# A change to a kernel

A Trainium2 kernel in raw Bass. Each change is traced through the code before it is run; then its result is given, and at the end why.

## The inputs

From the reference program:

~~~python
D_MODEL = 1024
BATCH = 1
SEQ = 256
DEPTH = 2
N_A_LAYERS = DEPTH // 2
N_B_LAYERS = DEPTH - N_A_LAYERS
POOL_WINDOWS = (2, 4, 8, 16)
N_POOL_GROUPS = len(POOL_WINDOWS)
POOL_GROUP = D_MODEL // N_POOL_GROUPS
HEAD_DIM = 64
N_HEADS = D_MODEL // HEAD_DIM
MOBA_BLOCK = 256
MOBA_TOPK = 3
Q_BLOCK = 128
NUM_BUCKETS = 32
MAX_DISTANCE = 128
D_FF = -(-8 * D_MODEL // (3 * 256)) * 256
EPS = 1e-6
DEPTH_2 = 1
CTX_LEN = 256
GRID_W = 64
HG_HEADS = 4
HG_DK = 128
HG_DV = 128
HG_KEY_WIDTH = HG_HEADS * HG_DK
HG_WIDTH = HG_HEADS * HG_DV
HG_CHUNK = 16
CM_CHUNK = 128
CM_GROUPS = 4
CM_WIDTH = 512
CM_GROUP_DIM = CM_WIDTH // CM_GROUPS
ROWS_PER_CHUNK = CM_CHUNK // GRID_W
SPLIT_IDX = (HG_KEY_WIDTH, 2 * HG_KEY_WIDTH, 3 * HG_KEY_WIDTH, 3 * HG_KEY_WIDTH + HG_WIDTH,
             3 * HG_KEY_WIDTH + 2 * HG_WIDTH, 3 * HG_KEY_WIDTH + 2 * HG_WIDTH + 2 * CM_WIDTH)
D_IN = 3 * HG_KEY_WIDTH + 2 * HG_WIDTH + 2 * CM_WIDTH + 2 * D_MODEL
N_EXPERTS = 64
TOP_K = 8
def setup_inputs(seed=0):
    out = dict(first_inputs(seed))
    for name, value in second_inputs(seed + 1).items():
        if name != "x":
            out[name + "_2"] = value
    return out
def setup_inputs(seed=0):
    import zlib
    import numpy as np
    out = dict(_drawn_inputs(seed))
    spreads = {}
    factors = {'ctx_2': 4.952,
     'c_ctx_2': 5.013,
     'g_post_ffn_2': 4.032,
     'lb_logits_2': 6.733,
     'g_hgrn_out_2': 2.775,
     'cm_ln_b_2': 5.651}
    for name, (base, spread) in spreads.items():
        noise = np.random.default_rng([zlib.crc32(name.encode()), seed]).standard_normal(out[name].shape)
        drawn = base * np.exp(spread * noise) if base else spread * noise
        out[name] = jnp.asarray(drawn.astype(out[name].dtype))
    for name, factor in factors.items():
        out[name] = (out[name] * factor).astype(out[name].dtype)
    return out
~~~

## The kernel

This version passes the check below. Parts that the changes do not touch are left out, as marked.

~~~python
import math
from contextlib import ExitStack, contextmanager
import numpy as np
import concourse.bass as bass
from concourse import mybir
P = 128
T = 256
NT = T // P
D = 1024
KD = D // P
D_FF = 2816
HID = 256
# ... lines 13 to 16 left out
HEADS = 16
# ... lines 18 to 31 left out
FEAT = {}
# ... lines 33 to 35 left out
    FEAT[_name] = (_at, _at + _n)
# ... lines 37 to 94 left out
    def add(self, name, k=1):
        self.n[name] = self.n.get(name, 0) + k
# ... lines 97 to 107 left out
def program(nc, stream, x, ctx, feat, rows, consts, pool_c, causal_c, buckets_c, rel_bias, w_router, w_spatial, out):
# ... lines 109 to 112 left out
    with es:
# ... lines 114 to 134 left out
        pool_m, pool_s, oneh, rb, rv, _ = place(
# ... lines 136 to 141 left out
        h2_hi, h2_lo, _ = place(att_end, ("h2_hi", [P, KD, T], f32r), ("h2_lo", [P, KD, T], f32r))
        ada_out, end = place(att_end, ("ada_out", [4, 6 * D]))
        bias, _ = place(size - 4 * HEADS * T, ("bias", [P, HEADS, T]))
        assert end <= size - 4 * HEADS * T
        fin_g, _ = place(unit_end, ("fin_g", [P, D]))
        tail = (size - 4 * (2 * 512 + 2 * D + NT * MOE_UNITS) - 64) // 32 * 32
        s0, gt1, gt2, comb, _ = place(
# ... lines 149 to 158 left out
        zf_c, _ = place(o_dir_at, ("zf_c", [P, 2, NT, 512]))
        zv_c, _ = place(ki_at, ("zv_c", [P, NT, 512]))
# ... lines 161 to 163 left out
        sgl, u_tok, vl, ga, gb, g_hi, g_lo, ln_g, ln_b, wst, sq, st8, st8b, mean, end = place(
# ... lines 165 to 169 left out
        (wr, wr_hi, wr_lo, br, sc, sel, best, gsc, gm8, gkeep, gkeep2, t64, wsum, _) = place(
            unit_end, ("wr", [P, KD, EXPERTS]), ("wr_hi", [P, KD, EXPERTS], f32r), ("wr_lo", [P, KD, EXPERTS], f32r),
            ("br", [P, EXPERTS]), ("sc", [P, NT, EXPERTS]), ("sel", [P, NT, EXPERTS]), ("best", [P, NT, 8, 8]),
            ("gsc", [P, NT, 8]), ("gm8", [P, NT, 8]), ("gkeep", [P, NT, 8]), ("gkeep2", [P, NT, 8]),
            ("t64", [P, NT, EXPERTS]), ("wsum", [P, NT]))
        ps = es.enter_context(nc.psum_tensor("ps", [P, 8, 512], f32))
# ... lines 176 to 195 left out
        hi_ready, lo_ready, piece_used = sem("hi_ready"), sem("lo_ready"), sem("piece_used")
        g_free = sem("g_free")
        x_ready, rms_ready, xn_ready = sem("x_ready"), sem("rms_ready"), sem("xn_ready")
        t_done, h_hi, h_lo = sem("t_done"), sem("h_hi"), sem("h_lo")
        silu_ready, act_ready, act_t, act_hi = sem("silu_ready"), sem("act_ready"), sem("act_t"), sem("act_hi")
        dve_step, act_step = sem("dve_step"), sem("act_step")
# ... lines 202 to 217 left out
        (sc_e, sc_t, sc_x, sc_m, sc_at, sc_ats, sc_r, sc_kh, sc_kk, sc_u, sc_o, sc_end, sc_flip, sc_sum) = (
            sem(n) for n in ("sc_e", "sc_t", "sc_x", "sc_m", "sc_at", "sc_ats", "sc_r", "sc_kh", "sc_kk", "sc_u",
                             "sc_o", "sc_end", "sc_flip", "sc_sum"))
        silu_g, gelu_r, gate_r = sem("silu_g"), sem("gelu_r"), sem("gate_r")
        (m_ms, m_rms, m_a, m_at, m_ahi, m_alo, m_v, m_z, m_b, m_bt, m_bhi, m_blo) = (
            sem(n) for n in ("m_ms", "m_rms", "m_a", "m_at", "m_ahi", "m_alo", "m_v", "m_z", "m_b", "m_bt", "m_bhi",
# ... lines 224 to 237 left out
        def _(sp):
# ... lines 239 to 245 left out
            sp.dma_start(ft[:, :], feat).then_inc(in_first, 16)
# ... lines 247 to 261 left out
        def _(pool):
# ... lines 263 to 288 left out
            nc.gpsimd.tensor_tensor(lbr[:, :, 0, :], lbr[:, :, 0, :], lbr[:, :, 1, :], ALU.subtract).then_inc(lb_diff, 1)
            pool.wait_ge(gate_ready, 1)
            for g, dst in enumerate((gt1, gt2)):
                nc.gpsimd.tensor_tensor(dst[:, :], dst[:, :], gate_rows[:, g, :], ALU.add).then_inc(pool_step, 1)
                pool.wait_ge(pool_step, g + 1)
                nc.gpsimd.tensor_tensor(dst[:, :], dst[:, :], gate_rows[:, 2 + g, :], ALU.mult).then_inc(gates_done, 1)
            pool.wait_ge(cx_ready, 2)
            nc.gpsimd.memset(ats[:, :, :], 0.0).then_inc(ats_zero, 1)
            pool.wait_ge(sc_sum, 2)
            row(ln_g[:, :], "ln_g").then_inc(in_merge, 16)
            row(ln_b[:, :], "ln_b").then_inc(in_merge, 16)
            pool.dma_start(wst[:, :, :].rearrange("p g q -> p (g q)"), w_spatial).then_inc(in_merge, 16)
# ... lines 301 to 304 left out
        def _(pe):
# ... lines 306 to 313 left out
            def done(last):
                last.then_inc(piece_used, 1)
# ... lines 316 to 318 left out
            def tok(k, t):
                return (slice(None), k, slice(t * P, (t + 1) * P))
            def free_fill():
                if pos.i is not None or pos.n.get("fill", 0) >= 2:
                    pe.wait_ge(g_free, pos("fill", -1))
            def chunk(hi, lo, kts=tuple(range(KD)), banks=None, waits=True):
                if banks is None:
                    free_fill()
                    b = pos.n.get("fill", 0) % 2
                    banks = (2 * b, 2 * b + 1)
                    pos.add("fill")
                for j in range(len(kts) // 2):
                    slot = piece()
                    for jj in range(2):
                        k = kts[2 * j + jj]
                        if waits:
                            wait_h(k)
                        for t in range(NT):
                            c = slice(jj * 512, (jj + 1) * 512)
                            last = three(ps[:, banks[t], :], hi[tok(k, t)], lo[tok(k, t)], w_hi[:, slot, c],
                                         w_lo[:, slot, c], k == kts[0], k == kts[-1])
                    done(last)
            def chunk_t(hi, lo):
                free_fill()
                b = pos.n["fill"] % 2
                pos.add("fill")
                for j in range(KD // 2):
                    slot = piece()
                    for jj in range(2):
                        k = 2 * j + jj
                        wait_h(k)
                        for m in range(4):
                            c = slice(jj * 512 + m * P, jj * 512 + (m + 1) * P)
                            o = ps[:, 2 * b + m // 2, (m % 2) * T:(m % 2 + 1) * T]
                            start = k == 0 and m % 2 == 0
                            pe.matmul(o, w_hi[:, slot, c], hi[:, k, :], start=start, stop=False, skip_group_check=True)
                            pe.matmul(o, w_lo[:, slot, c], hi[:, k, :], start=False, stop=False, skip_group_check=True)
# ... lines 356 to 372 stand in the diff
                b = pos.n["fill"] % 2
                slot = piece()
                for jj in range(2):
                    k = 2 * j + jj
                    for t in range(NT):
                        c = slice(jj * 512, (jj + 1) * 512)
                        last = three(ps[:, 2 * b + t, :], x_hi[tok(k, t)], x_lo[tok(k, t)], w_hi[:, slot, c],
                                     w_lo[:, slot, c], k == 0, k == KD - 1)
                done(last)
                if j == 3:
                    pos.add("fill")
            def unit_t(b):
                pe.wait_ge(act_ready, pos("act", 2))
                pos.add("act", 2)
                for j in range(2):
                    for t in range(NT):
                        last = pe.transpose(ps[:, 2 * b, j * T + t * P:j * T + (t + 1) * P],
                                            a_tok[:, t, j * P:(j + 1) * P], ident)
                last.then_inc(act_t, 1)
            def down(fills, stop=False):
                for j in range(2):
                    slot = piece()
                    pe.wait_ge(g_free, pos("fill", -fills))
                    for t in range(NT):
                        for h in range(2):
                            c = slice(h * 512, (h + 1) * 512)
# ... lines 399 to 401 left out
            def unit_step():
                for j in range(3):
                    gu(j)
                unit_t((pos.n["fill"] - 1) % 2)
                gu(3)
                down(1)
            def units(loops, peeled):
# ... lines 409 to 412 left out
                for b in range(4):
                    pe.matmul(ps[:, 4 + b, :], zero[:, :], x_hi[:, 0:2, :].rearrange("p k t -> p (k t)"),
                              start=True, stop=False, skip_group_check=True)
                for _ in range(peeled):
                    unit_step()
                with pos.loop(pe, loops, UNITS_PER | {"h": 0, "xn": 0}):
                    for _ in range(2):
                        unit_step()
                unit_t((pos.n["fill"] - 1) % 2)
# ... lines 422 to 424 left out
            pm0 = pool_m[:, 0:4 * T].rearrange("p (w t) -> p w t", w=4)
            pm1 = pool_m[:, 4 * T:].rearrange("p (w t) -> p w t", w=4)
            pe.wait_ge(xn_ready, 2)
            for j in range(4):
                for kk in range(2):
                    k = 2 * j + kk
                    o = ps[:, 4 + j, kk * T:(kk + 1) * T]
                    pe.matmul(o, xn[:, 0, k * P:(k + 1) * P], pm0[:, j, :], start=True, stop=False)
# ... lines 433 to 436 left out
            for j in range(2):
                slot = piece()
                for g in range(2):
                    grp = 2 * j + g
                    for kk in range(2):
                        wait_h(2 * grp + kk)
# ... lines 443 to 465 left out
            pe.wait_ge(g_free, pos("fill"))
# ... lines 467 to 505 left out
            def modulation(c):
                if c:
                    pe.wait_ge(ada_copied, c)
                for k in range(KD):
                    if k % 2 == 0:
                        slot = piece()
                    cols = slice((k % 2) * 512, (k % 2 + 1) * 512)
# ... lines 513 to 538 left out
            for c in range(2):
                chunk(x_hi, x_lo, banks=(4 + c, 6 + c), waits=False)
# ... lines 541 to 568 left out
            for _ in range(2):
                chunk(x_hi, x_lo)
            pe.wait_ge(g_free, pos("fill"))
            pe.wait_ge(cx_ready, 2)
            for r, (src, at) in enumerate(((xn, 1), (zv, 1), (zq, 2))):
                if at == 2:
                    pe.wait_ge(silu_g, 1)
                for t in range(NT):
                    s_ = xn[:, t, 0:512] if r == 0 else src[:, 0, t, :]
# ... lines 578 to 580 left out
            for g in range(4):
# ... lines 582 to 593 left out
                for h in range(GLA_HEADS):
                    c = slice(h * P, (h + 1) * P)
# ... lines 596 to 602 left out
                for h in range(GLA_HEADS):
# ... lines 604 to 606 left out
                    for lev, half in enumerate((CHUNK, 2 * CHUNK, 4 * CHUNK), 1):
# ... lines 608 to 612 left out
                if a == 0:
                    pe.wait_ge(sc_kk, d + 1)
                    for h in range(GLA_HEADS):
                        c = slice(h * P, (h + 1) * P)
                        last = pe.matmul(ps[:, 3, c], kh[:, c], zv[:, d, 0, c], start=True, stop=True)
                    last.then_inc(sc_u, 1)
                pe.wait_ge(sc_ats, g + 1)
                for h in range(GLA_HEADS):
                    c = slice(h * P, (h + 1) * P)
                    pe.matmul(ps[:, 4, c], ats[:, h, :], zv[:, d, a, c], start=True, stop=False)
                    state = s0[:, d, c] if a == 0 else s1[:, h, :]
                    last = pe.matmul(ps[:, 4, c], qp[:, h, :], state, start=False, stop=True)
                last.then_inc(sc_o, 1)
            pe.wait_ge(sc_end, 4)
            for t in range(NT):
# ... lines 628 to 663 stand in the diff
                chunk(x_hi, x_lo, banks=(4 + c, 6 + c), waits=False)
            pos.add("h", 8)
            norm_t()
            pe.wait_ge(r_w, 2)
            for k in range(KD):
                wait_h(k)
            for t in range(NT):
                for k in range(KD):
                    last = three(ps[:, t, 0:EXPERTS], x_hi[tok(k, t)], x_lo[tok(k, t)], wr_hi[:, k, :],
                                 wr_lo[:, k, :], k == 0, k == KD - 1)
# ... lines 674 to 677 left out
        def _(act):
            pos = Pos()
            def step(ins):
                ins.then_inc(act_step, 1)
                pos.add("step")
                act.wait_ge(act_step, pos("step"))
            def prep(k):
                for _ in range(k):
# ... lines 686 to 693 left out
                    if pos.i is not None or n >= RING:
                        act.wait_ge(piece_used, pos("piece", 1 - RING))
                    nc.scalar.activation(w_hi[:, n % RING, :], raw[:, n % RAW, :], ACT.Copy).then_inc(hi_ready, 1)
                    pos.add("piece")
            def ahead():
                prep(min(pos.n.get("pe", 0) + RING, N_PIECES) - pos.n.get("piece", 0))
            def root(parts, version=None, div=D):
                for t in range(NT):
                    if version is not None:
                        act.wait_ge(x_ready, version - 1 + t)
                    step(nc.scalar.activation(xn[:, t, :], parts[t], ACT.Square, accum_out=ss[:, t:t + 1]))
                nc.scalar.activation(rms[:, :], ss[:, :], ACT.Sqrt, scale=1.0 / div, bias=eps[:, :]).then_inc(
                    rms_ready, 1)
            def norm_hi(targets):
                for n, (dst, gain, shift) in enumerate(targets):
                    for j in range(4):
# ... lines 710 to 713 left out
                        for k in (2 * j, 2 * j + 1):
                            src = ps[:, 4 + j, (k % 2) * T:(k % 2 + 1) * T]
                            if gain is None:
                                ins = nc.scalar.activation(dst[:, k, :], src, ACT.Copy)
                            elif shift is None:
                                ins = nc.scalar.activation(dst[:, k, :], src, ACT.Copy, scale=gain[:, k:k + 1])
                            else:
                                ins = nc.scalar.activation(dst[:, k, :], src, ACT.Identity, scale=gain[:, k:k + 1],
                                                           bias=shift[:, k:k + 1])
                            ins.then_inc(h_hi, 1)
                    pos.add("h", 8)
                pos.add("t_done", 4)
            def unit_silu(b):
                act.wait_ge(piece_used, pos("pe"))
                if pos.i is not None or pos.n.get("act", 0) > 0:
                    act.wait_ge(act_ready, pos("act"))
                for t in range(NT):
                    nc.scalar.activation(sg[:, t, :], ps[:, 2 * b + t, 0:HID], ACT.Silu).then_inc(silu_ready, 1)
                pos.add("act", 2)
            def unit_hi(b):
                act.wait_ge(act_t, pos("t", 1))
                pos.add("t")
                nc.scalar.activation(a_hi[:, :, :], ps[:, 2 * b, :].rearrange("p (j t) -> p j t", j=2),
                                     ACT.Copy).then_inc(act_hi, 1)
# ... lines 738 to 759 left out
            def gates(zf, d, z):
                act.wait_ge(g_free, Z0 + z)
                step(nc.scalar.activation(zk[:, d, :, :], zf[:, d, :, :], ACT.Sigmoid, scale=-1.0))
                nc.scalar.activation(zf[:, d, :, :], zf[:, d, :, :], ACT.Sigmoid).then_inc(sig_ready, 1)
# ... lines 764 to 776 left out
            nc.scalar.activation(csil[:, :, :].rearrange("p k c -> p (k c)"), vec("c"), ACT.Silu).then_inc(c_silu, 1)
# ... lines 778 to 781 left out
            def after_chunks(k):
                for _ in range(k):
                    pos.add("pe", 4)
                    ahead()
# ... lines 786 to 795 left out
            for b in range(4):
# ... lines 797 to 801 left out
                nc.scalar.activation(pt0[:, :, :], ps[:, base + 1:base + 3, :].rearrange("p a (h q) -> p (a h) q", h=2),
                                     ACT.Copy).then_inc(pt0_ready, 1)
                if b < 3:
                    exps(b + 1)
                after_chunks(1)
                act.wait_ge(pv_done, b + 1)
                nc.scalar.activation(x_hi[:, 2 * b:2 * b + 2, :],
                                     ps[:, 6, :].rearrange("p (k t) -> p k t", k=2), ACT.Copy).then_inc(o_hi, 1)
                after_chunks(1)
            after_chunks(2)
            root([x_tok[:, t, :] for t in range(NT)], XR_WO)
            norm_hi([(x_hi, vec("norm_ffn1"), None)])
# ... lines 814 to 816 left out
            ahead()
            norm_hi([(x_hi, gains[:, 1, :], mod[:, :, 1])])
# ... lines 819 to 821 left out
            nc.scalar.activation(lb[:, :, :], lbr[:, :, 0, :], ACT.Sigmoid).then_inc(lb_ready, 1)
            after_chunks(1)
            root([x_tok[:, t, :] for t in range(NT)], XR_FIN)
            after_chunks(1)
# ... lines 826 to 829 left out
            after_chunks(1)
            norm_hi([(x_hi, gains[:, 0, :], mod[:, :, 0])])
            after_chunks(1)
# ... lines 833 to 836 left out
            after_chunks(3)
            gates(zf, 0, 7)
            nc.scalar.activation(zq[:, 0, :, :], zq[:, 0, :, :], ACT.Silu).then_inc(silu_g, 1)
            log(zf, 0, 3)
            act.wait_ge(flip_ready, 1)
            step(nc.scalar.activation(zk[:, 1, :, :], zf[:, 1, :, :], ACT.Sigmoid, scale=-1.0))
            nc.scalar.activation(zf[:, 1, :, :], zf[:, 1, :, :], ACT.Sigmoid).then_inc(sig_ready, 1)
            log(zf, 1, 4)
            for g in range(4):
# ... lines 846 to 848 left out
                for h in range(GLA_HEADS):
                    act.wait_ge(sc_e, 5 * g + h + 1)
                    nc.scalar.activation(ex[:, :, h, :], ps[:, 2 + h, :].rearrange("p (l t) -> p l t", l=4),
                                         ACT.Exp).then_inc(sc_x, 1)
                    nc.scalar.activation(ki[:, h, :], ps[:, 2 + h, 0:P], ACT.Exp, scale=-1.0).then_inc(sc_x, 1)
                act.wait_ge(sc_e, 5 * g + 5)
                nc.scalar.activation(qp[:, :, :], ps[:, 6, :].rearrange("p (h t) -> p h t", h=4),
                                     ACT.Exp).then_inc(sc_x, 1)
                if a == 0:
# ... lines 858 to 883 stand in the diff
            norm_hi([(x_hi, None, None)])
            for _ in range(2):
                pos.add("pe", 4)
                ahead()
            act.wait_ge(piece_used, pos("pe"))
            root([ps[:, 4 + 2 * t:6 + 2 * t, :].rearrange("p a b -> p (a b)") for t in range(NT)])
            root([x_tok[:, t, :] for t in range(NT)], XR_MIX)
            norm_hi([(x_hi, gains[:, 2, :], mod[:, 24:, 0])])
            act.wait_ge(r_mm, 1)
            nc.scalar.activation(sc[:, :, :], ps[:, 0:2, 0:EXPERTS], ACT.Sigmoid).then_inc(r_sig, 1)
            units(32, 0)
            act.wait_ge(piece_used, pos("pe"))
            root([ps[:, 4 + 2 * t:6 + 2 * t, :].rearrange("p a b -> p (a b)") for t in range(NT)])
        @block.vector
        def _(dve):
            pos = Pos()
            def step(ins):
                ins.then_inc(dve_step, 1)
                pos.add("step")
                dve.wait_ge(dve_step, pos("step"))
            def prep(k):
                for _ in range(k):
                    n = pos.n.get("piece", 0)
                    dve.wait_ge(hi_ready, pos("piece", 1))
                    nc.vector.tensor_tensor(w_lo[:, n % RING, :], raw[:, n % RAW, :],
                                            w_hi[:, n % RING, :].bitcast(f32), ALU.subtract).then_inc(lo_ready, 1)
                    pos.add("piece")
            def ahead():
                prep(min(pos.n.get("pe", 0) + RING, N_PIECES) - pos.n.get("piece", 0))
# ... lines 913 to 916 left out
            def norm_x(src):
                inverse()
                for t in range(NT):
                    nc.vector.tensor_scalar(xn[:, t, :], src[:, t, :], rstd[:, t:t + 1], None,
                                            ALU.mult).then_inc(xn_ready, 1)
            def norm_lo(targets):
                for dst_hi, dst, gain, shift in targets:
                    for k in range(KD):
                        dve.wait_ge(h_hi, pos("h", 2 * (k // 2) + 2))
                        src = ps[:, 4 + k // 2, (k % 2) * T:(k % 2 + 1) * T]
                        high = dst_hi[:, k, :].bitcast(f32)
                        if gain is None:
                            ins = nc.vector.tensor_tensor(dst[:, k, :], src, high, ALU.subtract)
                        elif shift is None:
                            ins = nc.vector.scalar_tensor_tensor(dst[:, k, :], src, gain[:, k:k + 1], high, ALU.mult,
                                                                 ALU.subtract)
                        else:
                            tmp = xn[:, 0, 0:T]
                            if k:
                                dve.wait_ge(h_lo, pos("h", k))
                            step(nc.vector.tensor_scalar(tmp, src, gain[:, k:k + 1], shift[:, k:k + 1], ALU.mult,
                                                         ALU.add))
                            ins = nc.vector.tensor_tensor(dst[:, k, :], tmp, high, ALU.subtract)
                        ins.then_inc(h_lo, 1)
                    pos.add("h", 8)
            def wide(t):
                return ps[:, 4 + 2 * t:6 + 2 * t, :].rearrange("p a b -> p (a b)")
            def add_residual():
                dve.wait_ge(piece_used, pos("pe"))
                for t in range(NT):
                    nc.vector.tensor_tensor(x_tok[:, t, :], x_tok[:, t, :], wide(t), ALU.add).then_inc(x_ready, 1)
            def unit_act(b, weight):
                for t in range(NT):
                    dve.wait_ge(silu_ready, pos("act", t + 1))
                    up = ps[:, 2 * b + t, HID:2 * HID]
                    if weight is None:
                        ins = nc.vector.tensor_tensor(a_tok[:, t, :], sg[:, t, :], up, ALU.mult)
                    else:
                        ins = nc.vector.scalar_tensor_tensor(a_tok[:, t, :], sg[:, t, :], comb[:, t, weight], up,
                                                             ALU.mult, ALU.mult)
                    ins.then_inc(act_ready, 1)
                pos.add("act", 2)
            def unit_lo(b):
                dve.wait_ge(act_hi, pos("t", 1))
                pos.add("t")
                nc.vector.tensor_tensor(a_lo[:, :, :], ps[:, 2 * b, :].rearrange("p (j t) -> p j t", j=2),
                                        a_hi[:, :, :].bitcast(f32), ALU.subtract).then_inc(g_free, 1)
# ... lines 964 to 985 left out
            def copy_queries(c):
                b = pos.n["fill"] % 2
                pos.add("fill")
                dve.wait_ge(piece_used, pos("pe"))
                k = slice(4 * c, 4 * c + 4)
                for r, dst in ((slice(0, DH), q_even), (slice(DH, P), q_odd)):
                    ins = nc.vector.tensor_copy(dst[r, k, :], ps[r, 2 * b:2 * b + 2, :].rearrange(
                        "p a (k t) -> p (a k) t", k=2))
                    if r.start:
                        ins.then_inc(g_free, 1)
                    else:
                        step(ins)
            def copy_fill(dst, transposed=False):
                b = pos.n["fill"] % 2
                pos.add("fill")
                dve.wait_ge(piece_used, pos("pe"))
                src = ps[:, 2 * b:2 * b + 2, :]
                if transposed:
                    src = src.rearrange("p a (k t) -> p (a k) t", k=2)
                nc.vector.tensor_copy(dst, src).then_inc(g_free, 1)
# ... lines 1006 to 1013 left out
            dve.wait_ge(piece_used, pos("pe"))
            for t in range(NT):
                step(nc.vector.tensor_tensor(xn[:, t, :], ps[:, 2 * t:2 * t + 2, :].rearrange("p a b -> p (a b)"),
                                             pool_s[:, :], ALU.mult))
                nc.vector.tensor_tensor(x_tok[:, t, :], x_tok[:, t, :], xn[:, t, :], ALU.add).then_inc(x_ready, 1)
# ... lines 1019 to 1025 left out
            nc.vector.tensor_tensor(ad[:, :, 2:4], csil[:, :, :], ad[:, :, 0:2].bitcast(f32),
                                    ALU.subtract).then_inc(ad_ready, 1)
# ... lines 1028 to 1054 left out
            def copy_modulation(c):
                pos.add("pe", 4)
                ahead()
                dve.wait_ge(piece_used, pos("pe"))
                nc.vector.tensor_copy(ada_out[:, c * 512:(c + 1) * 512], ps[0:4, 7, :]).then_inc(ada_copied, 1)
            raw_scores(0)
            for b in range(4):
# ... lines 1062 to 1066 left out
                nc.vector.tensor_tensor(p1, p1, rr[:, 4:8].unsqueeze(2).to_broadcast([P, 4, T]),
                                        ALU.mult).then_inc(p_ready, 1)
# ... lines 1069 to 1077 left out
                nc.vector.tensor_tensor(x_lo[:, 2 * b:2 * b + 2, :],
                                        ps[:, 6, :].rearrange("p (k t) -> p k t", k=2),
                                        x_hi[:, 2 * b:2 * b + 2, :].bitcast(f32), ALU.subtract).then_inc(o_lo, 1)
# ... lines 1081 to 1083 left out
            for m in (slice(0, 16), slice(24, 40)):
                parts = ps[:, 7, 4 * m.start:4 * m.stop].rearrange("p (m c) -> p m c", c=4)
# ... lines 1086 to 1089 left out
            for n, (g, m, c) in enumerate((("g_pre_mix", 8, 0), ("g_pre_mix", 8, 1), ("g_pre_ffn", 32, 0))):
                ins = nc.vector.scalar_tensor_tensor(gains[:, n, :], mod[:, m:m + 8, c], 1.0, vec(g), ALU.add, ALU.mult)
                if n < 2:
                    step(ins)
                else:
                    ins.then_inc(mod_ready, 1)
# ... lines 1096 to 1112 left out
            for t in range(NT):
                nc.vector.scalar_tensor_tensor(x_tok[:, t, :], x_tok[:, t, :], rstd[:, t:t + 1], fin_g[:, :],
                                               ALU.mult, ALU.mult).then_inc(x_ready, 1)
            def take(dst):
                pos.add("pe", 4)
                ahead()
                b = pos.n["fill"] % 2
                pos.add("fill")
                dve.wait_ge(piece_used, pos("pe"))
                nc.vector.tensor_copy(dst, ps[:, 2 * b:2 * b + 2, :]).then_inc(g_free, 1)
# ... lines 1123 to 1136 left out
            take(zf_c[:, 0, :, :])
            norm_x(x_tok)
            take(zf_c[:, 1, :, :])
            dve.wait_ge(lb_ready, 1)
            step(nc.vector.tensor_scalar(oml[:, :, :], lb[:, :, :], -1.0, 1.0, ALU.mult, ALU.add))
            forget(zf_c, 0, 1)
            forget(zf_c, 1, 2)
            take(zv_c[:, :, :])
            norm_lo([(x_hi, x_lo, gains[:, 0, :], mod[:, :, 0])])
            dve.wait_ge(gates_done, 2)
            take(zf[:, 0, :, :])
            for d in range(2):
                for t in range(NT):
                    dve.wait_ge(cx_exp, 2 * d + t + 1)
                    nc.vector.tensor_tensor(kc(d, t), kc(d, t), zk[:, d, t, :], ALU.mult).then_inc(cx_k, 1)
            take(xn[:, :, 0:512])
# ... lines 1153 to 1155 left out
            for dst in (zv[:, 0, :, :], zq[:, 0, :, :]):
                take(dst)
            forget(zf, 0, 3)
            for r, dst in enumerate((zf, zv, zq)):
                dve.wait_ge(flip_mm, r + 1)
                nc.vector.tensor_copy(dst[:, 1, :, :], ps[:, 2 * r:2 * r + 2, :]).then_inc(flip_ready, 1)
            forget(zf, 1, 4)
            dve.wait_ge(ats_zero, 1)
            for g in range(4):
# ... lines 1165 to 1171 left out
                for dst, src in ((ex[:, 0, :, :], qt), (ki[:, :, :], kt), (qp[:, :, :], qt)):
                    nc.vector.tensor_tensor(dst, dst, src, ALU.mult).then_inc(sc_m, 1)
                for lev, half in enumerate((CHUNK, 2 * CHUNK, 4 * CHUNK), 1):
                    for side, src in ((1, qt), (0, kt)):
                        dst = ex[:, lev, :, :].rearrange("p h (b s u) -> p h b s u", s=2, u=half)[:, :, :, side, :]
                        part = src.rearrange("p h (b s u) -> p h b s u", s=2, u=half)[:, :, :, side, :]
                        nc.vector.tensor_tensor(dst, dst, part, ALU.mult).then_inc(sc_m, 1)
# ... lines 1179 to 1181 left out
                if a == 0:
                    dve.wait_ge(sc_kh, d + 1)
                    nc.vector.tensor_tensor(kh[:, :], kh[:, :], zk[:, d, 0, :], ALU.mult).then_inc(sc_kk, 1)
                    dve.wait_ge(sc_u, d + 1)
                    for h in range(GLA_HEADS):
                        c = slice(h * P, (h + 1) * P)
                        step(nc.vector.scalar_tensor_tensor(s1[:, h, :], s0[:, d, c], dt[:, h, :], ps[:, 3, c],
                                                            ALU.mult, ALU.add))
                dve.wait_ge(sc_o, g + 1)
                nc.vector.tensor_copy(o_dir[:, d, a, :], ps[:, 4, :]).then_inc(sc_end, 1)
            dve.wait_ge(sc_flip, 1)
# ... lines 1193 to 1211 stand in the diff
            step(nc.vector.tensor_scalar(mean[:, :], mean[:, :], -1.0 / CM, None, ALU.mult))
            for t in range(NT):
# ... lines 1214 to 1219 stand in the diff
                step(nc.vector.scalar_tensor_tensor(vl[:, t, :], vl[:, t, :], rstd[:, t:t + 1], ln_g[:, :], ALU.mult,
                                                    ALU.mult))
                ins = nc.vector.tensor_tensor(vl[:, t, :], vl[:, t, :], ln_b[:, :], ALU.add)
                if t == 0:
# ... lines 1224 to 1257 stand in the diff
                ahead()
            def gated_residual(gate, ready):
                inverse()
                for t in range(NT):
                    step(nc.vector.scalar_tensor_tensor(xn[:, t, :], wide(t), rstd[:, t:t + 1], gate[:, :], ALU.mult,
                                                        ALU.mult))
                    nc.vector.tensor_tensor(x_tok[:, t, :], x_tok[:, t, :], xn[:, t, :], ALU.add).then_inc(ready, 1)
            gated_residual(gt1, x_ready)
            norm_x(x_tok)
            dve.wait_ge(in_router, 32)
            step(nc.vector.tensor_copy(wr_hi[:, :, :], wr[:, :, :]))
            nc.vector.tensor_tensor(wr_lo[:, :, :], wr[:, :, :], wr_hi[:, :, :].bitcast(f32), ALU.subtract
                                    ).then_inc(r_w, 2)
            norm_lo([(x_hi, x_lo, gains[:, 2, :], mod[:, 24:, 0])])
# ... lines 1272 to 1284 left out
            step(nc.vector.tensor_scalar(gkeep2[:, :, :], gkeep2[:, :, :], BIG, -BIG, ALU.mult, ALU.add))
# ... lines 1286 to 1293 left out
            step(nc.vector.tensor_tensor(t64[:, :, :], t64[:, :, :], sc[:, :, :], ALU.mult))
            step(nc.vector.reduce_sum(wsum[:, :], t64[:, :, :], AXX))
            step(nc.vector.reciprocal(wsum[:, :], wsum[:, :]))
            for t in range(NT):
                step(nc.vector.tensor_scalar(comb[:, t, 0:EXPERTS], t64[:, t, :], wsum[:, t:t + 1], ROUTED_SCALE,
                                             ALU.mult, ALU.mult))
# ... lines 1300 to 1302 left out
def kernel(**inputs):
    import concourse.bacc as _bacc
    from concourse.bass_utils import run_bass_kernel_spmd as _run
    nc, arrays, _ = assemble(_bacc, inputs)
    r = _run(nc, [arrays], core_ids=[0])
    return r.results[0]["out_dram"].reshape(1, T, D)
def stream_of(a):
    pieces = []
    def cols(w, c0, width=512):
        k = w.shape[0] // P
        part = w[:, c0:c0 + width].reshape(k // 2, 2, P, width)
        pieces.extend(part.transpose(0, 2, 1, 3).reshape(k // 2, P, 2 * width))
# ... lines 1315 to 1331 left out
    for c in range(4):
        cols(a["w_kv"], c * 512)
    for c in range(2):
        cols(a["w_q"][0], c * 512)
    for c in range(ADA_CHUNKS):
        cols(a["w_ada_2"][0], c * 512)
    for c in range(2):
        cols(a["w_o"][0], c * 512)
    ffn(1)
    w_in = a["w_in_2"][0]
    for c in (1, 2, 3):
# ... lines 1343 to 1351 stand in the diff
    out = np.empty((len(pieces) // 2, P, 2, PIECE), np.float32)
    for n, p in enumerate(pieces):
        out[n // 2, :, n % 2, :] = p
    return out.reshape(len(pieces) // 2, P, 2 * PIECE)
def layouts(a):
    consts, pool, causal, buckets = constants()
    feat = np.zeros((P, NFEAT), np.float32)
    def vec(name, v):
        lo, hi = FEAT[name]
        feat[:, lo:hi] = v.reshape(hi - lo, P).T
# ... lines 1362 to 1368 left out
    vec("g_hgrn", a["g_hgrn_out_2"][0])
    vec("b_ada", a["b_ada_2"][0])
    lo, hi = FEAT["b_spatial"]
    feat[:, lo:hi] = a["b_spatial_2"][0]
    lo, hi = FEAT["c"]
    feat[:, lo:hi] = np.stack([a["c_2"][0].reshape(KD, P).T, a["c_ctx_2"].reshape(KD, P).T], 2).reshape(P, 2 * KD)
# ... lines 1375 to 1387 left out
def assemble(bacc, inputs):
# ... lines 1389 to 1394 left out
    args["out"] = nc.dram_tensor("out_dram", (T, D), mybir.dt.float32, kind="ExternalOutput").ap()
    program(nc, **args)
    return nc, arrays, args
~~~

## The check

Each version is built for the chip and then run in the instruction-level simulator with its race detector on. The run must end, and the outputs must be finite and agree with the reference within bounds. A version can fail by a data race, a semaphore race, a deadlock, NaN or inf, wrong values, a read of memory that it has not written, or a refusal by the build. The simulator fills memory that was never written with NaN and refuses most reads of bytes that still belong to an earlier tile.

## Change 1, to the kernel above

~~~diff
--- before.py
+++ after.py
@@ -356,17 +356,17 @@
                             last = pe.matmul(o, w_hi[:, slot, c], lo[:, k, :], start=False, stop=k == KD - 1,
                                              skip_group_check=True)
                     done(last)
-            def norm_t():
+            def norm_t(parts=1):
                 for j in range(4):
                     for kk in range(2):
                         for t in range(NT):
-                            if j == 0 and kk == 0:
-                                pe.wait_ge(xn_ready, pos("xn", t + 1))
+                            if j % (4 // parts) == 0 and kk == 0:
+                                pe.wait_ge(xn_ready, pos("xn", NT * (j * parts // 4) + t + 1))
                             k = 2 * j + kk
                             last = pe.transpose(ps[:, 4 + j, kk * T + t * P:kk * T + (t + 1) * P],
                                                 xn[:, t, k * P:(k + 1) * P], ident)
                     last.then_inc(t_done, 1)
-                pos.add("xn", 2)
+                pos.add("xn", NT * parts)
             def gu(j):
                 if j == 0:
                     free_fill()
@@ -628,36 +628,40 @@
                 last = pe.matmul(ps[:, 5 + 1 - t, :], const("flip"), o_dir[:, 1, t, :], start=True, stop=True)
             last.then_inc(sc_flip, 1)
             pe.wait_ge(sc_sum, 2)
-            for _ in range(7):
+            for _ in range(3):
                 chunk(x_hi, x_lo)
-            pos.add("h", 8)
-            pe.wait_ge(g_free, pos("fill"))
             pe.wait_ge(m_a, 1)
             for t in range(NT):
                 for h in range(GLA_HEADS):
-                    last = pe.transpose(ps[:, h // 2, (h % 2) * T + t * P:(h % 2) * T + (t + 1) * P],
+                    last = pe.transpose(ps[:, 4 + h // 2, (h % 2) * T + t * P:(h % 2) * T + (t + 1) * P],
                                         o_dir[:, 0, t, h * P:(h + 1) * P], ident)
             last.then_inc(m_at, 1)
+            for _ in range(2):
+                chunk(x_hi, x_lo)
             pe.wait_ge(in_merge, 48)
             pe.wait_ge(m_v, 1)
             for t in range(NT):
                 for g in range(GLA_HEADS):
                     c = slice(g * P, (g + 1) * P)
-                    last = pe.matmul(ps[:, 2 + t, c], wst[:, g, :], vl[:, t, c], start=True, stop=True)
+                    last = pe.matmul(ps[:, 6 + t, c], wst[:, g, :], vl[:, t, c], start=True, stop=True)
             last.then_inc(m_z, 1)
+            chunk(x_hi, x_lo)
             pe.wait_ge(m_b, 1)
+            pe.wait_ge(m_alo, 1)
             for t in range(NT):
                 for h in range(GLA_HEADS):
                     last = pe.transpose(ps[:, 4 + h // 2, (h % 2) * T + t * P:(h % 2) * T + (t + 1) * P],
                                         u_tok[:, t, h * P:(h + 1) * P], ident)
             last.then_inc(m_bt, 1)
-            pe.wait_ge(m_alo, 1)
+            chunk(x_hi, x_lo)
+            pos.add("h", 8)
             pe.wait_ge(m_blo, 1)
             for c in range(2):
-                chunk(g_hi, g_lo, (0, 1, 2, 3), (4 + c, 6 + c), waits=False)
-            for c in range(2):
+                chunk(g_hi, g_lo, (0, 1, 2, 3), (4 + 2 * c, 5 + 2 * c), waits=False)
+                if c == 0:
+                    pe.wait_ge(g_free, pos("fill"))
                 chunk(g_hi, g_lo, (4, 5, 6, 7), (c, 2 + c), waits=False)
-            norm_t()
+            norm_t(2)
             for k in range(KD):
                 wait_h(k)
             for c in range(2):
@@ -858,26 +862,34 @@
                     act.wait_ge(sc_r, d + 1)
                     nc.scalar.activation(kh[:, :], ps[:, 2, :], ACT.Exp).then_inc(sc_kh, 1)
             act.wait_ge(sc_sum, 2)
-            for c, (dst, fn, ready) in enumerate((
-                    (sgl[:, :, :], ACT.Silu, silu_g), (u_tok[:, :, :], ACT.Gelu_apprx_tanh, gelu_r),
-                    (vl[:, :, :], ACT.Gelu_apprx_tanh, gelu_r), (ga[:, :, 0:512], ACT.Sigmoid, gate_r),
-                    (ga[:, :, 512:], ACT.Sigmoid, gate_r), (gb[:, :, 0:512], ACT.Sigmoid, gate_r),
-                    (gb[:, :, 512:], ACT.Sigmoid, gate_r))):
-                pos.add("pe", 4)
-                ahead()
+            def function(c, dst, fn, ready):
                 act.wait_ge(g_free, Z0 + 8 + c)
                 nc.scalar.activation(dst, dst, fn).then_inc(ready, 1)
             act.wait_ge(m_ms, 1)
             nc.scalar.activation(st8b[:, :], st8[:, :], ACT.Sqrt, scale=1.0 / P, bias=eps[:, :]).then_inc(m_rms, 1)
+            after_chunks(1)
+            function(0, sgl[:, :, :], ACT.Silu, silu_g)
+            after_chunks(1)
+            function(1, u_tok[:, :, :], ACT.Gelu_apprx_tanh, gelu_r)
+            after_chunks(1)
+            function(2, vl[:, :, :], ACT.Gelu_apprx_tanh, gelu_r)
             act.wait_ge(m_at, 1)
             ga_, _ = FEAT["g_hgrn"]
-            nc.scalar.activation(g_hi[:, 0:4, :], ps[:, 0:2, :].rearrange("p a (h t) -> p (a h) t", h=2), ACT.Copy,
+            nc.scalar.activation(g_hi[:, 0:4, :], ps[:, 4:6, :].rearrange("p a (h t) -> p (a h) t", h=2), ACT.Copy,
                                  scale=ft[:, ga_:ga_ + 1]).then_inc(m_ahi, 1)
+            after_chunks(1)
             act.wait_ge(m_ms, 2)
             nc.scalar.activation(rms[:, :], ss[:, :], ACT.Sqrt, scale=1.0 / CM, bias=eps[:, :]).then_inc(m_rms, 1)
+            function(3, ga[:, :, 0:512], ACT.Sigmoid, gate_r)
+            after_chunks(1)
+            function(4, ga[:, :, 512:], ACT.Sigmoid, gate_r)
+            after_chunks(1)
+            function(5, gb[:, :, 0:512], ACT.Sigmoid, gate_r)
             act.wait_ge(m_bt, 1)
             nc.scalar.activation(g_hi[:, 4:8, :], ps[:, 4:6, :].rearrange("p a (h t) -> p (a h) t", h=2),
                                  ACT.Copy).then_inc(m_bhi, 1)
+            after_chunks(1)
+            function(6, gb[:, :, 512:], ACT.Sigmoid, gate_r)
             for _ in range(4):
                 pos.add("pe", 2)
                 ahead()
@@ -1193,19 +1205,25 @@
             for t in range(NT):
                 nc.vector.tensor_tensor(o_dir[:, 0, t, :], o_dir[:, 0, t, :], ps[:, 5 + t, :],
                                         ALU.add).then_inc(sc_sum, 1)
-            for dst in (sgl[:, :, :], u_tok[:, :, :], vl[:, :, :], ga[:, :, 0:512], ga[:, :, 512:], gb[:, :, 0:512],
-                        gb[:, :, 512:]):
-                take(dst)
             o = o_dir[:, 0, :, :]
             o8 = o.rearrange("p t (h n) -> p (t h) n", h=GLA_HEADS)
             sq8 = sq[:, :, :].rearrange("p t (h n) -> p (t h) n", h=GLA_HEADS)
+            dve.wait_ge(sc_sum, 2)
             step(nc.vector.tensor_tensor(sq[:, :, :], o, o, ALU.mult))
             nc.vector.reduce_sum(st8[:, :], sq8, AXX).then_inc(m_ms, 1)
             dve.wait_ge(m_rms, 1)
             step(nc.vector.reciprocal(st8b[:, :], st8b[:, :]))
             step(nc.vector.tensor_tensor(o8, o8, st8b[:, :].unsqueeze(2).to_broadcast([P, 8, P]), ALU.mult))
+            take(sgl[:, :, :])
             dve.wait_ge(silu_g, 2)
             nc.vector.tensor_tensor(o, o, sgl[:, :, :], ALU.mult).then_inc(m_a, 1)
+            take(u_tok[:, :, :])
+            take(vl[:, :, :])
+            gh, _ = FEAT["g_hgrn"]
+            dve.wait_ge(m_ahi, 1)
+            nc.vector.scalar_tensor_tensor(g_lo[:, 0:4, :], ps[:, 4:6, :].rearrange("p a (h t) -> p (a h) t", h=2),
+                                           ft[:, gh:gh + 1], g_hi[:, 0:4, :].bitcast(f32), ALU.mult,
+                                           ALU.subtract).then_inc(m_alo, 1)
             dve.wait_ge(gelu_r, 2)
             dve.wait_ge(in_merge, 48)
             step(nc.vector.reduce_sum(mean[:, :], vl[:, :, :], AXX))
@@ -1214,6 +1232,7 @@
                 step(nc.vector.tensor_scalar(vl[:, t, :], vl[:, t, :], mean[:, t:t + 1], None, ALU.add))
             step(nc.vector.tensor_tensor(sq[:, :, :], vl[:, :, :], vl[:, :, :], ALU.mult))
             nc.vector.reduce_sum(ss[:, :], sq[:, :, :], AXX).then_inc(m_ms, 1)
+            take(ga[:, :, 0:512])
             dve.wait_ge(m_rms, 2)
             step(nc.vector.reciprocal(rstd[:, :], rms[:, :]))
             for t in range(NT):
@@ -1224,34 +1243,34 @@
                     step(ins)
                 else:
                     ins.then_inc(m_v, 1)
-            gh, _ = FEAT["g_hgrn"]
-            dve.wait_ge(m_ahi, 1)
-            nc.vector.scalar_tensor_tensor(g_lo[:, 0:4, :], ps[:, 0:2, :].rearrange("p a (h t) -> p (a h) t", h=2),
-                                           ft[:, gh:gh + 1], g_hi[:, 0:4, :].bitcast(f32), ALU.mult,
-                                           ALU.subtract).then_inc(m_alo, 1)
+            take(ga[:, :, 512:])
             dve.wait_ge(m_z, 1)
             bs, _ = FEAT["b_spatial"]
             for t in range(NT):
                 for g in range(GLA_HEADS):
                     c = slice(g * P, (g + 1) * P)
-                    ins = nc.vector.scalar_tensor_tensor(u_tok[:, t, c], ps[:, 2 + t, c], ft[:, bs + g:bs + g + 1],
+                    ins = nc.vector.scalar_tensor_tensor(u_tok[:, t, c], ps[:, 6 + t, c], ft[:, bs + g:bs + g + 1],
                                                          u_tok[:, t, c], ALU.add, ALU.mult)
                     if t == 1 and g == 3:
                         ins.then_inc(m_b, 1)
                     else:
                         step(ins)
+            take(gb[:, :, 0:512])
             dve.wait_ge(m_bhi, 1)
             nc.vector.tensor_tensor(g_lo[:, 4:8, :], ps[:, 4:6, :].rearrange("p a (h t) -> p (a h) t", h=2),
                                     g_hi[:, 4:8, :].bitcast(f32), ALU.subtract).then_inc(m_blo, 1)
-            for _ in range(4):
-                pos.add("pe", 2)
-                ahead()
-            dve.wait_ge(gate_r, 4)
-            dve.wait_ge(piece_used, pos("pe"))
-            for t in range(NT):
-                for src, gate in ((wide(t), ga), (ps[:, 2 * t:2 * t + 2, :].rearrange("p a b -> p (a b)"), gb)):
-                    step(nc.vector.tensor_tensor(gate[:, t, :], gate[:, t, :], src, ALU.mult))
-                nc.vector.tensor_tensor(xn[:, t, :], ga[:, t, :], gb[:, t, :], ALU.add).then_inc(xn_ready, 1)
+            take(gb[:, :, 512:])
+            for c in range(2):
+                for _ in range(2):
+                    pos.add("pe", 2)
+                    ahead()
+                dve.wait_ge(gate_r, 3 + c)
+                dve.wait_ge(piece_used, pos("pe"))
+                cols = slice(c * 512, (c + 1) * 512)
+                for t in range(NT):
+                    for bank, gate in ((4 + 2 * c + t, ga), (c + 2 * t, gb)):
+                        step(nc.vector.tensor_tensor(gate[:, t, cols], gate[:, t, cols], ps[:, bank, :], ALU.mult))
+                    nc.vector.tensor_tensor(xn[:, t, cols], ga[:, t, cols], gb[:, t, cols], ALU.add).then_inc(xn_ready, 1)
             norm_lo([(x_hi, x_lo, None, None)])
             for _ in range(2):
                 pos.add("pe", 4)
@@ -1343,9 +1362,11 @@
         cols(w_in, c * 512)
     for c in (1, 2, 3, 0, 4, 5, 6, 7, 8, 9, 10):
         cols(w_in, c * 512)
-    for w in (a["w_branch_a_2"][0], a["w_branch_b_2"][0], a["w_out_2"][0]):
-        for c in range(2):
-            cols(w, c * 512)
+    for c in range(2):
+        cols(a["w_branch_a_2"][0], c * 512)
+        cols(a["w_branch_b_2"][0], c * 512)
+    for c in range(2):
+        cols(a["w_out_2"][0], c * 512)
     egu, edn = a["w_expert_gu_2"][0], a["w_expert_down_2"][0]
     units([(egu[e], 0, HID) for e in range(EXPERTS)] + [(a["w_shared_gu_2"][0], 0, HID)],
           [(edn[e], 0) for e in range(EXPERTS)] + [(a["w_shared_down_2"][0], 0)])
~~~

### Trace

1. Hunks in diff order.
- `norm_t(parts=1)`: waits on `xn_ready` at each part; `pos` "xn" advances by `NT * parts`.
- PE merge: seven chunks become 3+2+1+1 with other work between; `m_a` transposes move from banks 0-1 to 4-5, spatial matmuls from 2-3 to 6-7; the `m_alo` wait moves ahead of the second transposes; branch chunks go a0, b0, a1, b1 in banks (4,5), (0,2), (6,7), (1,3); `norm_t(2)`.
- ACT: the loop becomes `function(c, ...)` calls between `after_chunks(1)`; `g_hi` is read from banks 4-5.
- DVE: the takes are spread out, `sc_sum` wait added, `g_lo` moved up, the gated sum split by column half.
- `stream_of`: branch weights interleaved by c.

2. `norm_t`. With parts=1, `j % 4 == 0` holds at j=0 only and the offset is `NT*0`, so old callers are unchanged. With parts=2, j=0 waits for +1, +2 and j=2 for `2*(2*2//4)+t+1` = +3, +4. DVE makes 2 increments per column half, 4 in all, and "xn" advances 4. j=0,1 read k=0..3, columns 0..511, which the c=0 half wrote; j=2,3 read 512..1023. The count and columns agree.

3. Stream order. Each branch `cols` has 512 rows, so k=4 and 2 pieces. New stream: a c0, b c0, a c1, b c1. PE takes `(0, 1, 2, 3)` then `(4, 5, 6, 7)` for each c, two pieces each. ACT still advances 4 times 2; DVE twice 2 for each c. Both sum to 8.

4. Can the first transposes land on banks 4-5 while they are in use? Bank 4's scan outputs were copied with `sc_end`, and PE waits for 4. Banks 5 and 6 hold the flip results read by the DVE adds; PE has `pe.wait_ge(sc_sum, 2)`. Fills use `2 * b` and `2 * b + 1`, banks 0-3 only. ACT reads 4-5 after `m_at`, DVE after `m_ahi`, so those two reads do not coincide. The next writer is the second transpose set, behind the new `m_alo` wait, which also follows `m_ahi`. This removes the collision.

5. Banks 6-7. Spatial matmuls come after `m_v`; DVE reads `ps[:, 6 + t, c]` after `m_z` and signals `m_b`, for which PE waits before the next transposes, well before branch chunk a1 writes 6-7. Banks 4-5 for a0: `m_blo` follows `m_bhi`, and PE waits for it. Banks 0,2 for b0: `if c == 0: pe.wait_ge(g_free, pos("fill"))` covers every take; b1 on 1,3 is later on PE.

6. Does the split gated sum collide with PE? For c=0 DVE reads `4 + 2*c + t` = 4,5 and `c + 2*t` = 0,2, which match `banks[t]`. It waits for 4 more pieces, a0 and b0 both. Meanwhile PE writes 6,7,1,3. For c=1 DVE reads 6,7,1,3 while PE may transpose into 4,5. At j=0, t=0, PE writes bank 4 after +1 while DVE is on bank 5; bank 5 is written at j=1, after +2. At j=2, bank 6 after +3 while DVE reads bank 7; j=3 writes 7 after +4. The Trainium skill's PSUM page makes a collision a matter of bank and quadrant; no bank is shared here.

7. Deadlock, with B the piece count before chunk C0 and F the earlier fills. ACT waits `m_ms` 1, which DVE now computes before any take, from `o` alone. ACT preps through C0; DVE `take(sgl)` waits B+4. C1 needs g_free F, C2 needs F+1.
- `function(0)` releases `silu_g` 2, DVE signals `m_a` and takes u; ACT's second `after_chunks` supplies its hi pieces. Third likewise for vl.
- PE after C2 waits `m_a`, already issued before `take(u_tok)`. ACT waits `m_at`, DVE waits `m_ahi`: a chain, no cycle.
- C3 needs F+2 and C4 needs F+3, met by the u and vl takes. ACT preps after C3 and then waits `m_ms` 2; DVE signals it before `take(ga[:, :, 0:512])`. `m_rms` 2 is issued before `function(3)` waits for that take.
- `m_v` precedes the ga1 take; that take needs C4, which precedes the `m_v` wait on PE. C5 needs F+4. `m_b` precedes the gb0 take; ACT preps C5 before `function(5)`, then `m_bt`.
- C6 needs F+5 (ga1). DVE's gb1 take needs ACT's last `after_chunks`, which is after `m_bhi`; that needs `m_bt`, issued before C6. PE's full g_free wait needs gb1, which needs C6 only.
RING is left out, but at each of these points both preparers have run `ahead()` for the preceding chunk, as the former loop did. No cycle appears.

8. Semaphore values. Take order is sgl, u, vl, ga0, ga1, gb0, gb1, so `Z0 + 8 + c` for c=0..6 still names the right fill. `gelu_r` 2 covers u and vl. `gate_r` 3 covers ga0 and gb0 (ACT order ga0, ga1, gb0), 4 covers gb1: `gate_r, 3 + c` is sufficient.

9. DVE's own dependences. The square of `o` now comes right after the adds; the Trainium skill's VectorE page warns that the drain does not protect a same-engine read after write. `dve.wait_ge(sc_sum, 2)` protects it. The `o8` product is stepped before the multiply by `sgl`. `ss` reaches ACT through `m_ms`; each gate product is stepped before the add into `xn`; `vl` and `u_tok` edits are stepped or signalled.

10. Earlier writes and overlays. `sq` and `st8` are written sooner; DVE had waited `sc_flip`, behind all scan matmuls, so scan operands are finished with. `g_hi` and `g_lo` are now written while C3-C6 read `x_hi`. Could they overlay it? The placement sizes are left out. In the name list they sit between `gb` and `ln_g`, both of which the earlier version wrote while those chunks read `x_hi`, so printed lines point to no overlap.

11. `x_hi` rewrite: ACT waits `t_done`, after C6 on the in-order PE. `pos.add("h", 8)` still follows the seventh chunk, so `wait_h` values hold. `g_lo` reads one PSUM tensor with `g_hi` in SBUF and `ft` as a pointer scalar, which is legal. `after_chunks` is defined earlier; `wide` remains in use.

12. Weighing: counts, banks and stream order agree, and no cycle was found. The riskiest new access is `norm_t(2)` writing banks 4-5 while DVE still works on the c=1 half; the per-part `xn_ready` wait together with the disjoint banks 6,7,1,3 closes it. What remains is the unseen placement and ring size. A pass is expected.

Verdict before the run: it passes the check (chance of passing: 89 in 100).

### Result

The version passed the check.

## Why change 1 passed

A near version failed with a data race:

~~~text
PsumBankConflict: PSUM bank conflict (core 0): DVE READ(ps) and the earlier PE WRITE(ps) both use PSUM bank 5, partitions 0-31, and nothing orders them: the earlier instruction is PE instruction #3805 and engine DVE is only synchronized with PE instructions through #3797.
Prior Instruction I-3645 :  PE Matmult out=[dt.float32@ps_set+2944:[[4096, 128], [1, 128]]] in=[dt.float32@cst_56_set:[[1408, 128], [1, 128]], dt.float32@xn_55_set+1408:[[2048, 128], [1, 128]]] start_tensor_calc=True stop_tensor_calc=True is_transpose=True tile_size=(128, 128) tile_position=(0, 0)  update:S[t_done]++1
[cut]
~~~

From that version to this one:

~~~diff
--- before.py
+++ after.py
@@ -658,5 +658,5 @@
             pe.wait_ge(m_blo, 1)
             for c in range(2):
-                chunk(g_hi, g_lo, (0, 1, 2, 3), (4 + c, 6 + c), waits=False)
+                chunk(g_hi, g_lo, (0, 1, 2, 3), (4 + 2 * c, 5 + 2 * c), waits=False)
                 if c == 0:
                     pe.wait_ge(g_free, pos("fill"))
@@ -1269,5 +1269,5 @@
                 cols = slice(c * 512, (c + 1) * 512)
                 for t in range(NT):
-                    for bank, gate in ((4 + c + 2 * t, ga), (c + 2 * t, gb)):
+                    for bank, gate in ((4 + 2 * c + t, ga), (c + 2 * t, gb)):
                         step(nc.vector.tensor_tensor(gate[:, t, cols], gate[:, t, cols], ps[:, bank, :], ALU.mult))
                     nc.vector.tensor_tensor(xn[:, t, cols], ga[:, t, cols], gb[:, t, cols], ALU.add).then_inc(xn_ready, 1)
~~~

The easiest place to break was the overlap that `norm_t(2)` opens. After the c=0 half's two `xn_ready` increments, PE may transpose into banks 4 and 5 (j=0, 1) while DVE still works on the c=1 half. What keeps it right is the bank choice `(4 + 2 * c, 5 + 2 * c)` in the chunk call, matched by `4 + 2 * c + t` in the gated sum: c=0 owns 4, 5 and c=1 owns 6, 7, so j=0, 1 write only banks whose DVE reads precede the increments PE waited for. Banks 6 and 7 are written at j=2, 3, each after the c=1 increment that follows DVE's read of it.

The near version used `(4 + c, 6 + c)` and `4 + c + 2 * t`, so c=1 sat in banks 5 and 7. Its message shows a PE transpose from `xn` with `update:S[t_done]++1` in bank 5 (offset 2944 less 5 × 512 is 384) and a DVE read of bank 5 that nothing orders: likely the c=1, t=0 product with `ga`.

The rule, that two engines on one bank and quadrant need an order, stands in the message and in the Trainium skill's PSUM page. That page measures it as a hardware error on trn2; this near version on a chip is not run.

The trace in hindsight. The forecast was right. Step 6 decided it: it listed c=1's banks as 6, 7, 1, 3 against the transposes' 4, 5, the separation the near version lacked. One detail there is terse but true: "bank 5 is written at j=1, after +2". The +2 wait already stands in j=0 at t=1, since `j % (4 // parts) == 0 and kk == 0` guards each t; j=1 simply follows it in PE's order, so the safety holds. Step 6's "j=3 writes 7 after +4" holds the same way through j=2. Recounted and sound: four `xn_ready` increments, eight branch pieces, `gate_r` 3 and 4, seven takes. Steps 7 and 10 rested on left-out lines (ring size, placement of `g_hi`); the pass settles both doubts in the simulator only.

To carry over. When a wait is split so that the next PE stage starts after half of a PSUM reader's work, list the banks the early half frees, the banks the later half still reads and the banks the new stage writes first. The new stage's first banks must not be among those the later half still reads (same bank and quadrant), unless something orders those writes after the reads.
